# Background schedule of the adaLN modulation and gate products: queue order, accumulator slots and PSUM bank choice across pool lifetimes

A Trainium2 kernel in Tile, reviewed for correctness before it was run.

## The reference

~~~python
import jax, jax.numpy as jnp
from jax import lax
import numpy as np
D_MODEL = 2048
BATCH = 1
SEQ = 512
DEPTH = 1
HEAD_DIM = 128
N_HEADS_A = D_MODEL // 256
N_KV_A = max(1, N_HEADS_A // 4)
N_HEADS_B = D_MODEL // 256
GRID_W = 64
NA_ROWS = 8
NA_COLS = 16
Q_BLOCK = 128
ROPE_THETA = 10000.0
ROPE_AXIS_DIM = HEAD_DIM // 2
D_FF = -(-(8 * D_MODEL) // (3 * 256)) * 256
NORM_EPS = 1e-6
IN_SPLITS = (
    N_HEADS_A * HEAD_DIM,
    N_KV_A * HEAD_DIM,
    N_KV_A * HEAD_DIM,
    N_HEADS_B * HEAD_DIM,
    N_HEADS_B * HEAD_DIM,
    N_HEADS_B * HEAD_DIM,
    D_MODEL,
    D_MODEL,
)
D_IN = sum(IN_SPLITS)
kernel_name = "hybrid_gqa_natten_gated_encoder_block"
def rms_norm(x, w):
    xf = x.astype(jnp.float32)
    y = xf * lax.rsqrt(jnp.mean(xf * xf, axis=-1, keepdims=True) + NORM_EPS)
    return (y * w.astype(jnp.float32)).astype(x.dtype)
def axial_rope_tables(S):
    t = jnp.arange(S, dtype=jnp.int32)
    row = (t // GRID_W).astype(jnp.float32)
    col = (t % GRID_W).astype(jnp.float32)
    inv = ROPE_THETA ** (-jnp.arange(0, ROPE_AXIS_DIM, 2, dtype=jnp.float32) / ROPE_AXIS_DIM)
    ang = jnp.concatenate([row[:, None] * inv[None], col[:, None] * inv[None]], axis=-1)
    return jnp.cos(ang), jnp.sin(ang)
def apply_rope(x, cos, sin):
    xf = x.astype(jnp.float32).reshape(*x.shape[:-1], HEAD_DIM // 2, 2)
    x0, x1 = xf[..., 0], xf[..., 1]
    c = cos[None, :, None, :]
    s = sin[None, :, None, :]
    out = jnp.stack([x0 * c - x1 * s, x0 * s + x1 * c], axis=-1)
    return out.reshape(x.shape).astype(x.dtype)
def global_gqa(q, k, v):
    B, S, HQ, hd = q.shape
    KVH = k.shape[2]
    G = HQ // KVH
    nb = S // Q_BLOCK
    scale = hd ** -0.5
    qb = q.reshape(B, nb, Q_BLOCK, KVH, G, hd).transpose(1, 0, 2, 3, 4, 5)
    def one_block(qblk):
        s = jnp.einsum('bqkgd,bskd->bkgqs', qblk, k).astype(jnp.float32) * scale
        p = jax.nn.softmax(s, axis=-1).astype(v.dtype)
        return jnp.einsum('bkgqs,bskd->bqkgd', p, v)
    o = lax.map(one_block, qb)
    return o.transpose(1, 0, 2, 3, 4, 5).reshape(B, S, HQ * hd)
def neighbourhood_attention(q, k, v, rpb):
    B, S, H, hd = q.shape
    rows = S // GRID_W
    kr = min(NA_ROWS, rows)
    nk = kr * NA_COLS
    nb = S // Q_BLOCK
    scale = hd ** -0.5
    t = jnp.arange(S, dtype=jnp.int32)
    r = t // GRID_W
    col = t % GRID_W
    rs = jnp.clip(r - kr // 2, 0, rows - kr)
    cs = jnp.clip(col - NA_COLS // 2, 0, GRID_W - NA_COLS)
    key_r = rs[:, None, None] + jnp.arange(kr, dtype=jnp.int32)[None, :, None]
    key_c = cs[:, None, None] + jnp.arange(NA_COLS, dtype=jnp.int32)[None, None, :]
    shape3 = (S, kr, NA_COLS)
    idx = (key_r * GRID_W + key_c).reshape(nb, Q_BLOCK, nk)
    rel_r = jnp.broadcast_to(key_r - r[:, None, None] + (NA_ROWS - 1), shape3).reshape(nb, Q_BLOCK, nk)
    rel_c = jnp.broadcast_to(key_c - col[:, None, None] + (NA_COLS - 1), shape3).reshape(nb, Q_BLOCK, nk)
    qb = q.reshape(B, nb, Q_BLOCK, H, hd).transpose(1, 0, 2, 3, 4)
    def one_block(args):
        qblk, ib, rr, rc = args
        kb = k[:, ib]
        vb = v[:, ib]
        bias = rpb[:, rr, rc].astype(jnp.float32)
        s = jnp.einsum('bqhd,bqnhd->bhqn', qblk, kb).astype(jnp.float32) * scale + bias[None]
        p = jax.nn.softmax(s, axis=-1).astype(v.dtype)
        return jnp.einsum('bhqn,bqnhd->bqhd', p, vb)
    o = lax.map(one_block, (qb, idx, rel_r, rel_c))
    return o.transpose(1, 0, 2, 3, 4).reshape(B, S, H * hd)
def setup_inputs(seed: int = 0) -> dict:
    key = jax.random.key(seed)
    ks = jax.random.split(key, 20)
    f32 = jnp.float32
    D = D_MODEL
    def w(k, shape, fan_in):
        return jax.random.normal(k, shape, f32) * (fan_in ** -0.5)
    def gain(k, shape):
        return 1.0 + 0.05 * jax.random.normal(k, shape, f32)
    return {
        "x": jax.random.normal(ks[0], (BATCH, SEQ, D), f32),
        "c": jax.random.normal(ks[1], (BATCH, D), f32),
        "w_ada": w(ks[2], (DEPTH, D, 6 * D), D) * 0.5,
        "b_ada": 0.02 * jax.random.normal(ks[3], (DEPTH, 6 * D), f32),
        "norm1_w": gain(ks[4], (DEPTH, D)),
        "w_in": w(ks[5], (DEPTH, D, D_IN), D),
        "q_norm_w": gain(ks[6], (DEPTH, HEAD_DIM)),
        "k_norm_w": gain(ks[7], (DEPTH, HEAD_DIM)),
        "nat_rpb": 0.1 * jax.random.normal(ks[8], (DEPTH, N_HEADS_B, 2 * NA_ROWS - 1, 2 * NA_COLS - 1), f32),
        "w_oa": w(ks[9], (DEPTH, N_HEADS_A * HEAD_DIM, D), N_HEADS_A * HEAD_DIM),
        "w_ob": w(ks[10], (DEPTH, N_HEADS_B * HEAD_DIM, D), N_HEADS_B * HEAD_DIM),
        "w_out": w(ks[11], (DEPTH, D, D), D),
        "norm2_w": gain(ks[12], (DEPTH, D)),
        "w_ffn_gate": w(ks[13], (DEPTH, D, D_FF), D),
        "w_ffn_up": w(ks[14], (DEPTH, D, D_FF), D),
        "w_ffn_down": w(ks[15], (DEPTH, D_FF, D), D_FF),
        "final_w": gain(ks[16], (D,)),
    }
def reference(x, c, w_ada, b_ada, norm1_w, w_in, q_norm_w, k_norm_w, nat_rpb,
              w_oa, w_ob, w_out, norm2_w, w_ffn_gate, w_ffn_up, w_ffn_down, final_w):
    B, S, D = x.shape
    cos, sin = axial_rope_tables(S)
    offs = np.cumsum(IN_SPLITS)[:-1].tolist()
    c_act = jax.nn.silu(c)
    for l in range(DEPTH):
        mod = c_act @ w_ada[l] + b_ada[l]
        sh1, sc1, g1, sh2, sc2, g2 = [m[:, None, :] for m in jnp.split(mod, 6, axis=-1)]
        h = rms_norm(x, norm1_w[l]) * (1.0 + sc1) + sh1
        proj = h @ w_in[l]
        qa, ka, va, qb, kb, vb, ga, gb = jnp.split(proj, offs, axis=-1)
        qa = qa.reshape(B, S, N_HEADS_A, HEAD_DIM)
        ka = ka.reshape(B, S, N_KV_A, HEAD_DIM)
        va = va.reshape(B, S, N_KV_A, HEAD_DIM)
        qa = apply_rope(rms_norm(qa, q_norm_w[l]), cos, sin)
        ka = apply_rope(rms_norm(ka, k_norm_w[l]), cos, sin)
        ya = global_gqa(qa, ka, va)
        yb = neighbourhood_attention(
            qb.reshape(B, S, N_HEADS_B, HEAD_DIM),
            kb.reshape(B, S, N_HEADS_B, HEAD_DIM),
            vb.reshape(B, S, N_HEADS_B, HEAD_DIM),
            nat_rpb[l])
        merged = jax.nn.sigmoid(ga) * (ya @ w_oa[l]) + jax.nn.sigmoid(gb) * (yb @ w_ob[l])
        x = x + g1 * (merged @ w_out[l])
        h2 = rms_norm(x, norm2_w[l]) * (1.0 + sc2) + sh2
        ff = (jax.nn.silu(h2 @ w_ffn_gate[l]) * (h2 @ w_ffn_up[l])) @ w_ffn_down[l]
        x = x + g2 * ff
    return rms_norm(x, final_w)
_drawn_inputs = setup_inputs
def setup_inputs(seed=0):
    import zlib
    import numpy as np
    out = dict(_drawn_inputs(seed))
    spreads = {}
    factors = {'b_ada': 3.074,
     'norm1_w': 8.0,
     'q_norm_w': 8.0,
     'k_norm_w': 8.0,
     'nat_rpb': 8.0,
     'norm2_w': 3.782}
    for name, (base, spread) in spreads.items():
        noise = np.random.default_rng([zlib.crc32(name.encode()), seed]).standard_normal(out[name].shape)
        drawn = base * np.exp(spread * noise) if base else spread * noise
        out[name] = __import__('jax').numpy.asarray(drawn.astype(out[name].dtype))
    for name, factor in factors.items():
        out[name] = (out[name] * factor).astype(out[name].dtype)
    return out
~~~

## The kernel before

This version deadlocked:

~~~text
DeadlockException: Deadlock detected!
Tile sb_12433 (needed by I-12437, InstTensorTensor from kernel.py::854) is waiting for a slot of tag 'tb' of pool 'wq' (bufs=1); all of that tag's slots are held by sb_12351.
Tile raw_12728 (needed by I-12729, InstDMACopy from kernel.py::115) is waiting for a slot of tag 'raw' (without tag= or offset=, a tile's tag is its name) of pool 'wq' (bufs=1); all of that tag's slots are held by sb_12507.
Tile sa_12512 (needed by I-12514, InstTensorTensor from kernel.py::851) is waiting for a slot of tag 'ta' of pool 'wq' (bufs=2); all of that tag's slots are held by sa_12350, sa_12432.
Tile raw_12834 (needed by I-12835, InstDMACopy from kernel.py::115) is waiting for a slot of tag 'raw' (without tag= or offset=, a tile's tag is its name) of pool 'wp' (bufs=4); all of that tag's slots are held by raw_12622, raw_12624, raw_12730, sa_12506.
Tile mm_12615 (needed by I-12644, InstMatmult from kernel.py::109) is waiting for a slot of tag 'mm' (without tag= or offset=, a tile's tag is its name) of pool 'ps' (bufs=4); all of that tag's slots are held by mm_12012, mm_12013, mm_12014, mm_12015.
If the tiles on a line above must be live at the same time, raise bufs= for their tag or give some of them another tag.
  line 1184, in kernel: with tile.TileContext(nc) as tc:
~~~

Parts that the change does not touch are left out, as marked.

~~~python
import collections
import functools
import itertools
from contextlib import ExitStack
import numpy as np
import concourse.bass as bass
import concourse.tile as tile
from concourse import mybir
from concourse._compat import with_exitstack
from concourse.masks import make_identity
F32 = mybir.dt.float32
F32R = mybir.dt.float32r
AF = mybir.ActivationFunctionType
ALU = mybir.AluOpType
AX = mybir.AxisListType
P = 128
D = 2048
T = 512
NT = T // P
KT = D // P
HD = 128
GRID_W = 64
ROWS = T // GRID_W
WIN = 16
HALF = WIN // 2
DFF = 5632
FT = DFF // P
EPS = 1e-6
SCALE = HD ** -0.5
NEG = -1.0e30
QA, KA, VA, QB, KB, VB, GA, GB = 0, 1024, 1280, 1536, 2560, 3584, 4608, 6656
# ... lines 32 to 65 left out
def encoder_block(ctx: ExitStack, tc, xp, xT, c, w_ada, ada1_w, b_ada, norm1_w, w_in, q_norm_w, k_norm_w, bias,
                  w_oa, w_ob, w_out, norm2_w, w_gate, w_up, w_down, final_w, rope, out):
    nc = tc.nc
    V, S, G = nc.vector, nc.scalar, nc.gpsimd
    const = ctx.enter_context(tc.tile_pool(name="const", bufs=1))
    small = ctx.enter_context(tc.tile_pool(name="small", bufs=4))
    ps = ctx.enter_context(tc.tile_pool(name="ps", bufs=1, space=bass.MemoryType.PSUM))
    edge = ctx.enter_context(tc.tile_pool(name="edge", bufs=1, side="right"))
    edge.tile([P, 56], F32, name="edge")
    wp = tc.alloc_tile_pool(name="wp", bufs=3, side="right")
    io = tc.alloc_tile_pool(name="io", bufs=3, side="right")
    aside = tc.alloc_tile_pool(name="aside", bufs=2, side="right")
# ... lines 78 to 80 left out
    def buffer(tag, shape, dt, first, name=None):
# ... lines 82 to 84 left out
        return (wp if n < first else wq).tile(shape, dt, tag=tag, name=name or tag, bufs=first if n < first else more)
    def restart():
        taken.update({t: -1 - taken[t] for t in ("raw", "whl")})
    def raw_tile(name="raw"):
        return buffer("raw", [P, 1024], F32, wbufs["raw"], name)
# ... lines 90 to 93 left out
    dram = ctx.enter_context(tc.tile_pool(name="dram", bufs=1, space=bass.MemoryType.DRAM))
    def bank(tag):
        return ps.tile([P, 512], F32, tag=tag, name=tag, bufs={"mm": 4, "S": 2, "T": 1, "Y": 1}[tag])
    const.tile([P, 48], F32, name="left_edge")
    ident = const.tile([P, P], F32, name="ident")
    make_identity(nc, ident)
    ones = const.tile([P, P], F32, name="ones")
# ... lines 101 to 104 left out
    def pair(pool, tag, width, bufs):
        return (pool.tile([P, width], F32R, tag=tag + "h", name=tag + "h", bufs=bufs),
                pool.tile([P, width], F32R, tag=tag + "l", name=tag + "l", bufs=bufs))
    def mm3(o, lh, ll, rh, rl, start, stop, **kw):
        nc.tensor.matmul(o, lh, rh, start=start, stop=False, **kw)
        nc.tensor.matmul(o, lh, rl, start=False, stop=False, **kw)
        nc.tensor.matmul(o, ll, rh, start=False, stop=stop, **kw)
    def unit(w, k0, nk, c0, ncol):
        raw = raw_tile()
        r3 = raw[:, :nk * ncol].rearrange("p (k n) -> p k n", k=nk)
        nc.sync.dma_start(r3, w[k0 * P:(k0 + nk) * P, c0:c0 + ncol].rearrange("(k p) n -> p k n", p=P))
        return raw[:, :nk * ncol], r3
    def wsplit(w, k0, nk, c0, ncol, eng=V):
        raw, _ = unit(w, k0, nk, c0, ncol)
        hi, lo = wtiles()
        split(hi[:, :nk * ncol], lo[:, :nk * ncol], raw, eng)
        v = lambda t: t[:, :nk * ncol].rearrange("p (k n) -> p k n", k=nk)
        return v(hi), v(lo)
    bg = []
    later = []
    soon = []
    pace = {"steps": 1}
    paces = []
    mods = []
    mod = {"steps": 0, "due": 0, "bank": "Y"}
    def mod_step():
        while mods:
            try:
                next(mods[0])
                return
            except StopIteration:
                mods.pop(0)
                while len(soon) > 1:
                    soon.pop(0)[1]()
    def pump():
        if paces:
            pace["steps"] = paces.pop(0)
        due = [f for n, f in soon if n <= 0]
        soon[:] = [(n - 1, f) for n, f in soon if n > 0]
        for f in due:
            f()
        if later:
            later.pop(0)()
        for _ in range(pace["steps"]):
            advance()
        mod["due"] += mod["steps"]
        while mod["due"] >= 1:
            mod["due"] -= 1
            mod_step()
    def advance():
        if bg:
            try:
                next(bg[0])
            except StopIteration:
                bg.pop(0)
                advance()
    def form1(ws, c0, g, xs, banks, evac, eng=V):
        nk = 8 // g
        n = len(xs)
        for k0 in range(0, n, nk):
            m = min(nk, n - k0)
# ... lines 166 to 173 left out
        for wi, bs in enumerate(banks):
            for j in range(g):
                evac(wi, j, bs[j])
    def form2(w, c0, xs, evac, r0=0, eng=V, tiles=range(NT), tags=("mm",) * NT):
        n = len(xs)
        banks = {i: bank(tags[i]) for i in tiles}
        for k0 in range(0, n, 2):
            m = min(2, n - k0)
# ... lines 182 to 190 left out
    def rsqrt_mean(ssq, n, width, ms=None, t=None):
        ms = (small.tile([P, 24], F32, tag="ms", name="ms") if ms is None else ms)[:, :width]
        r = small.tile([P, 24], F32, tag="rr", name="rr")[:, :width]
        t = (small.tile([P, 24], F32, tag="rt", name="rt") if t is None else t)[:, :width]
# ... lines 195 to 201 left out
    def square(src, acc):
        junk = io.tile([P, 512], F32, tag="io", name="junk")
        S.activation(junk, src, AF.Square, accum_out=acc)
    def row_rstd(acc):
        ssq = small.tile([P, 1], F32, tag="ssq", name="ssq")
        V.reduce_sum(ssq, acc, axis=AX.X)
        return rsqrt_mean(ssq, D, 1)
    p_x = tc.alloc_tile_pool(name="p_x", bufs=1, side="right")
    vrow = io.tile([P, 512], F32, tag="io", name="vrow")[:112, :P]
# ... lines 211 to 216 left out
    silu = p_x.tile([P, 1], F32, name="silu")
    S.activation(silu, ones[:, 0:1], AF.Silu)
    zero = lambda: p_x.tile([P, 1], F32, tag="zero", name="zero", bufs=1)
    z = zero()
    V.memset(z, 0.0)
    vps = bank("Y")
    nc.tensor.transpose(vps[:, :112], vrow, ident[:112, :112])
    vec = const.tile([P, 112], F32, name="vec")
    cact = const.tile([P, KT], F32, name="cact")
    with tc.high_priority():
        S.activation(cact, vps[:, 0:16], AF.Silu, bias=z)
        z = zero()
        V.memset(z, 0.0)
    V.tensor_copy(vec, vps[:, :112])
    n1, n2 = vec[:, 16:32], vec[:, 32:48]
    b_sh1, b_sc1, b_sh2, b_sc2 = (vec[:, 48 + 16 * i:64 + 16 * i] for i in range(4))
    s1 = const.tile([P, KT], F32, name="s1")
    t1 = const.tile([P, KT], F32, name="t1")
    s2 = const.tile([P, KT], F32, name="s2")
    t2 = const.tile([P, KT], F32, name="t2")
    accp = aside
    def ada_units(cols, w):
        nj = len(cols)
        nk = 1024 // (nj * w)
        for k0 in range(0, KT, nk):
            raw = raw_tile()
            r4 = raw.rearrange("p (k c n) -> p k c n", k=nk, c=nj)
            for j, col in enumerate(cols):
                src = w_ada[k0 * P:(k0 + nk) * P, col:col + w]
                nc.sync.dma_start(r4[:, :, j], src.rearrange("(k p) n -> p k n", p=P))
            yield k0, raw
    def ada_acc(cols, w):
        acc = accp.tile([P, 1024], F32, tag="acc", name="acc", bufs=2)
        n = len(cols) * w
        for k0, raw in ada_units(cols, w):
            for e in range(2):
                sl = slice(e * n, (e + 1) * n)
                S.activation((raw if k0 else acc)[:, sl], raw[:, sl], AF.Copy, scale=cact[:, k0 + e:k0 + e + 1])
            if k0:
                V.tensor_add(acc, acc, raw)
            yield None
        V.tensor_add(acc[:, :n], acc[:, :n], acc[:, n:])
        yield acc
    def ada_done(y, k0, n, s, b_s, nw, t, b_t):
        sl = slice(k0, k0 + n)
        V.tensor_add(s[:, sl], y[:, :n], b_s[:, sl])
        V.tensor_add(t[:, sl], y[:, n:2 * n], b_t[:, sl])
        V.scalar_tensor_tensor(s[:, sl], s[:, sl], 1.0, nw[:, sl], op0=ALU.add, op1=ALU.mult)
    def ada_mod(sh, sc, k0, n, to):
        for acc in ada_acc((sc + k0 * P, sh + k0 * P), n * P):
            if acc is None:
                yield
        def total():
            y = bank(mod["bank"])
            for j in range(2 * n):
                nc.tensor.matmul(y[:, j:j + 1], acc[:, j * P:(j + 1) * P], ones[:, 0:1], start=True, stop=True)
            ada_done(y, k0, n, *to)
        soon.append((1, total))
    def ada_gate(col, q, dst):
        for acc in ada_acc((col + q * 512,), 512):
            if acc is None:
                yield
        def total():
            y = bank(mod["bank"])
            nc.tensor.matmul(y, ones, acc[:, :512], start=True, stop=True)
            o = io.tile([P, 512], F32, tag="io", name="ada_o")
            nc.sync.dma_start(o[0:1, :], b_ada[:, col + q * 512:col + (q + 1) * 512])
            V.tensor_add(o[0:1, :], o[0:1, :], y[0:1, :])
            nc.sync.dma_start(dst[q], o[0:1, :])
        soon.append((1, total))
    def rows(dst, src):
        for q in range(4):
            nc.sync.dma_start(dst[:, q * 512:(q + 1) * 512], src[q].partition_broadcast(P).rearrange("p o d -> p (o d)"))
    p_h = tc.alloc_tile_pool(name="p_h", bufs=1, side="left")
    p_q = tc.alloc_tile_pool(name="p_q", bufs=1, side="left")
    st = lambda dt: p_q.tile([P, 512], dt, tag="st", name="st", bufs=2 * NT)
    q_acc = [st(F32) for _ in range(NT)]
    rp = p_q.tile([P, NT, 2, HD], F32, name="rp")
    g_acc = [p_x.tile([P, T], F32, name=f"g_acc{j}") for j in range(12)]
    xnT = [p_h.tile([P, T], F32, tag=f"h{k}l", name=f"xnT{k}") for k in range(KT)]
    sums = [p_x.tile([P, T], F32, name=f"sq_sum{e}") for e in range(2)]
    for k in range(KT):
# ... lines 299 to 302 left out
        sq = p_x.tile([P, T], F32, tag="sq", name="sq", bufs=4)
# ... lines 304 to 309 left out
    call = p_x.tile([P, D], F32, name="call")
    for q in range(4):
        cb = bank("mm")
        for i in range(NT):
            wide(cb, cact[:, 4 * q + i:4 * q + i + 1], i)
# ... lines 315 to 318 left out
    def token_rstd():
        with tc.high_priority():
            V.tensor_add(sums[0], sums[0], sums[1])
            ssq = bank("T")
            for i in range(NT):
                nc.tensor.matmul(ssq[:, i:i + 1], sums[0][:, i * P:(i + 1) * P], ones[:, 0:1],
                                 start=i == 0, stop=i == NT - 1, skip_group_check=True)
            r = rsqrt_mean(ssq[:, :NT], D, NT, *(p_x.tile([P, 24], F32, tag=t, name=t, bufs=1) for t in ("first", "second")))
            rb = bank(next(turn))
            for i in range(NT):
                wide(rb, r[:, i:i + 1], i)
            rw = p_x.tile([P, T], F32, name="rw")
            S.activation(rw, rb, AF.Copy)
        return rw
    sg_a = [dram.tile([P, T], F32, name=f"sga{j}") for j in range(KT)]
    sg_b = [dram.tile([P, T], F32, name=f"sgb{j}") for j in range(KT)]
    kv_b = [bank("mm") for _ in range(NT)]
    hT = []
    sn = const.tile([P, KT], F32, name="sn")
    V.scalar_tensor_tensor(sn, b_sc1, 1.0, n1, op0=ALU.add, op1=ALU.mult)
    def ada1_part(k, j, y):
        raw = p_x.tile([P, D], F32, tag="raw", name="raw", bufs=3)
# ... lines 341 to 344 left out
                V.tensor_scalar(s1[:, k:k + 1], y, n1[:, k:k + 1], sn[:, k:k + 1], op0=ALU.mult, op1=ALU.add)
            else:
                V.tensor_add(t1[:, k:k + 1], y, b_sh1[:, k:k + 1])
    def ada1(k):
        y = small.tile([P, 2], F32, tag="ada_y", name="ada_y")
        for j in range(2):
            ada1_part(k, j, y[:, j:j + 1])
    def features(k0, k1):
        with tc.high_priority():
            for k in range(k0, k1):
                hf = io.tile([P, T], F32, tag="io", name="hf")
                V.scalar_tensor_tensor(hf, xnT[k], s1[:, k:k + 1], r, op0=ALU.mult, op1=ALU.mult)
                hT.append(pair(p_h, f"h{k}", T, 1))
                hi, lo = hT[k]
                S.activation(hi, hf, AF.Identity, bias=t1[:, k:k + 1])
                V.scalar_tensor_tensor(lo, hf, t1[:, k:k + 1], hi, op0=ALU.add, op1=ALU.subtract)
    A_ENDS, B_ENDS = (0, 1, 2, 4, 8, 12, 16), (0, 2, 6, 10, 14, 16)
    GROUPS = ((QA, q_acc, A_ENDS), (GA, g_acc[:4], A_ENDS), (GA + 512, g_acc[4:8], B_ENDS), (GA + 1024, g_acc[8:], B_ENDS))
    ada1_part(0, 0, p_x.tile([P, 24], F32, tag="first", name="ada_y", bufs=1)[:, 0:1])
    r = token_rstd()
    ada1_part(0, 1, p_x.tile([P, 24], F32, tag="second", name="ada_y", bufs=1)[:, 0:1])
    g1_d, g2_d = ([dram.tile([1, 512], F32, name=f"g{n}d{q}") for q in range(4)] for n in (1, 2))
    mods.extend(ada_mod(3 * D, 4 * D, k, 2, (s2, b_sc2, n2, t2, b_sh2)) for k in range(0, KT, 2))
    mods.extend(ada_gate(2 * D, q, g1_d) for q in range(4))
    mods.extend(ada_gate(5 * D, q, g2_d) for q in range(4))
    for k1 in range(1, KT + 1):
        features(k1 - 1, k1)
        if k1 <= 2 or k1 % 2 == 0:
            a0 = k1 - (1 if k1 <= 2 else 2)
            ks = range(a0, k1)
            hi, lo = wsplit(w_in, a0, len(ks), KA, 512)
            for k in ks:
                for i in range(NT):
                    sl = slice(i * P, (i + 1) * P)
                    nc.tensor.matmul(kv_b[i], hT[k][0][:, sl], hi[:, k - a0], start=k == 0, stop=False)
                    nc.tensor.matmul(kv_b[i], hT[k][0][:, sl], lo[:, k - a0], start=False, stop=False)
                for i in range(NT):
                    sl = slice(i * P, (i + 1) * P)
                    nc.tensor.matmul(kv_b[i], hT[k][1][:, sl], hi[:, k - a0], start=False, stop=k == KT - 1)
        if k1 == KT:
            kv = []
            for i in range(NT):
                kv.append(st(F32))
                S.activation(kv[i], kv_b[i], AF.Copy)
        for c0, accs, ends in GROUPS:
            if k1 not in ends:
# ... lines 391 to 393 left out
            for k in range(a0, k1, 2):
                m = min(2, k1 - k)
                hi, lo = wsplit(w_in, k, m, c0, 512)
                ws.update({k + e: (hi[:, e], lo[:, e]) for e in range(m)})
            for i, acc in enumerate(accs):
                sl = slice(i * P, (i + 1) * P)
                b = bank(next(turn))
                for k in range(a0, k1):
                    (wh, wl), (hh, hl) = ws[k], hT[k]
# ... lines 403 to 418 left out
    def keep_gate(dst):
        def evac(w, j, b):
            o = aside.tile([P, T], F32, tag="as", name="go", bufs=4)
# ... lines 422 to 424 left out
    def gates(dst, base, j0, j1, eng=V):
        for j in range(j0, j1, 2):
            form1([w_in], base + j * P, 2, hT, [[bank("mm"), bank("mm")]], keep_gate(dst[j:]), eng)
    p_a = tc.alloc_tile_pool(name="p_a", bufs=1, side="right")
    nc.sync.dma_start(rp, rope.rearrange("p (i s d) -> p i s d", i=NT, s=2))
    nw = {}
    for nm, w in (("q", q_norm_w), ("k", k_norm_w)):
        nw[nm] = small.tile([P, HD], F32, tag=f"nw{nm}", name=f"nw{nm}", bufs=1)
        nc.sync.dma_start(nw[nm], w.partition_broadcast(P).rearrange("p o d -> p (o d)"))
    def head_ssq(src, nh, acc):
        for h in range(nh):
            junk = io.tile([P, 512], F32, tag="io", name="junk")[:, :HD]
            S.activation(junk, src[:, h * HD:(h + 1) * HD], AF.Square, accum_out=acc[:, h:h + 1])
    def norm_rope(src, nh, i, r, w, dst):
# ... lines 439 to 441 left out
        a, b, rot = (p_a.tile([P, 512], F32, tag="rt", name="rt", bufs=3) for _ in range(3))
# ... lines 443 to 448 left out
        V.tensor_add(a[:, :n], a[:, :n], rot[:, :n])
        tp = bank("T")
        for h in range(nh):
            nc.tensor.transpose(tp[:, h * P:(h + 1) * P], a[:, h * HD:(h + 1) * HD], ident)
# ... lines 453 to 455 left out
    def rstds(srcs, nh):
        ssq = small.tile([P, 16], F32, tag="ssq16", name="ssq16")[:, :NT * nh]
# ... lines 458 to 474 left out
    q = pair(p_a, "q", 4 * T, 1)
    bg.extend([normed(kv, 2, nw["k"], kT), normed(q_acc, 4, nw["q"], q), values()])
    q1 = [st(F32) for _ in range(NT)]
    mod["steps"] = 1
    form2(w_in, QA + 512, hT, lambda i, b: S.activation(q1[i], b, AF.Copy))
    mod["steps"] = 0
    while bg or soon:
        pump()
    y_d = [dram.tile([P, T], F32, name=f"y{h}") for h in range(16)]
    def keep_y(h, yb):
        o = aside.tile([P, T], F32, tag="as", name="yo", bufs=4)
        S.activation(o, yb, AF.Copy)
        nc.scalar.dma_start(y_d[h], o)
    def softmax(pool, src, scale, w, bufs=2, on_act=False):
        mx = small.tile([P, 1], F32, tag="mx", name="mx")
        V.reduce_max(mx, src, axis=AX.X)
        V.tensor_scalar(mx, mx, -scale, None, op0=ALU.mult)
        e = pool.tile([P, 512], F32, tag="e", name="e", bufs=bufs)[:, :w]
        sm = small.tile([P, 1], F32, tag="sm", name="sm")
        S.activation(e, src, AF.Exp, bias=mx, scale=scale, accum_out=sm)
        rs = small.tile([P, 1], F32, tag="rs", name="rs")
# ... lines 496 to 501 left out
    def att_a(h, q, j, kv):
# ... lines 503 to 505 left out
        for i in range(NT):
            if i % 2 == 0:
                pts.append(pair(p_a, "pt", 2 * T, 3))
            sl = slice(j * T + i * P, j * T + (i + 1) * P)
            sc = bank("S")
            mm3(sc, q[0][:, sl], q[1][:, sl], kh, kl, True, True)
            e = softmax(p_a, sc, SCALE, T)
            tp = bank("T")
            for k in range(NT):
                nc.tensor.transpose(tp[:, k * P:(k + 1) * P], e[:, k * P:(k + 1) * P], ident)
            hi, lo = (t.rearrange("p (k q) -> p k q", k=NT)[:, :, i % 2 * P:(i % 2 + 1) * P] for t in pts[-1])
            split(hi, lo, tp.rearrange("p (k q) -> p k q", k=NT))
        yb = bank("Y")
        for n, pt in enumerate(pts):
            ys = yb[:, n * 256:(n + 1) * 256]
# ... lines 521 to 528 left out
    gates(sg_a, GA, 12, 16)
    while bg or soon:
        pump()
    for h in range(4):
# ... lines 533 to 536 left out
    ORDER = (1, 2, 3, 5, 6, 7, 4)
    HALVES = ((1,), (2, 3), (5, 6), (7, 4)), ((1,), (2, 4), (5, 6), (7, 3))
    BANK = {1: "mm", 2: "mm", 3: "mm", 5: "mm", 6: "S", 7: "S", 4: "Y"}
    def half(t, n=2):
        return t.rearrange("p (a q n) -> p a q n", q=2, n=256) if n == 2 else t.rearrange("p (q n) -> p q n", q=2)
    def form_pool(name, side):
        return tc.alloc_tile_pool(name=name, bufs=1, side=side, reuse_waits="tile")
# ... lines 544 to 550 left out
    def wforms(w, k0, c0, turned=False):
# ... lines 552 to 556 left out
        ta = wq.tile([P, 1024], F32, tag="ta", name="ta", bufs=2)
        tb = wq.tile([P, 1024], F32, tag="tb", name="tb", bufs=1)
# ... lines 559 to 570 left out
    def group7(wsrc, xs, order, dst, turned=False, after=None):
        bk = {r: bank(BANK[r]) for r in ORDER}
        for n, s in enumerate(order):
            w = wsrc(s)
            for r in ORDER:
                (wh, wl), (xh, xl) = w[r], xs[s][r]
                for q in range(2):
                    for c in range(2):
                        o = bk[r][:, c * 256:(c + 1) * 256]
                        cs = slice(c * P, (c + 1) * P)
                        first, last = n == 0 and q == 0 and c == 0, n == len(order) - 1 and q == 1
                        if turned:
                            mm3(o, xh[:, q, cs], xl[:, q, cs], wh[:, q], wl[:, q], first, last, skip_group_check=True)
# ... lines 584 to 589 left out
        with tc.high_priority():
            p1 = io.tile([P, 512], F32, tag="io", name="p1").rearrange("p (c n) -> p c n", c=2)
# ... lines 592 to 599 left out
    class Blocks:
        def __init__(self, parts):
            self.parts = parts
        def __getitem__(self, ix):
            part = self.parts[ix[1]]
            return part if len(ix) == 2 else part[:, ix[2]]
    restart()
    wq = form_pool("wq", "right")
    x_in = [form_pool(f"x{s}", "left") for s in range(KT // 4)]
    c_in = form_pool("cin", "right")
    def h_forms(s):
# ... lines 611 to 614 left out
        sa = wq.tile([P, 1024], F32, tag="ta", name="sa", bufs=2)
        sb = wq.tile([P, 1024], F32, tag="tb", name="sb", bufs=1)
# ... lines 617 to 628 left out
        d = {1: plain(0, 0), 7: plain(0, 1), 2: plain(1, 0), 4: plain(1, 1), 3: tuple(half(t, 1) for t in x3)}
        d.update({r: tuple(half(t)[:, n] for t in x56) for n, r in enumerate((5, 6))})
        return d
    hx = {s: h_forms(s) for s in range(KT // 4)}
    quads = lambda t: t.rearrange("p (a t q n) -> p a t q n", a=2, t=2, q=2)
    group_d = {c0: dram.tile([P, 2048], F32, name=f"in{c0}")
               for c0 in (*range(GB + 1024, GB + 2048, 512), *range(QB, GA, 512))}
    mod.update(bank="T", steps=0.5)
    def projected(c0):
        turned = VB <= c0 < GA
        wbufs["at"] = 48 if turned else 16
        c = c_in.tile([P, 2048], F32, tag="c", name="cin", bufs=1)
# ... lines 641 to 650 left out
    for c0 in (GB + 1024, GB + 1536, VB, QB, KB, VB + 512, QB + 512, KB + 512):
        projected(c0)
    mod.update(steps=0, bank="Y")
    while soon:
        pump()
    wbufs["at"] = 0
# ... lines 657 to 663 left out
    p_ml = tc.alloc_tile_pool(name="p_ml", bufs=1, side="left", reuse_waits="tile")
    p_ya = tc.alloc_tile_pool(name="p_ya", bufs=1, side="left", reuse_waits="tile")
    p_b = tc.alloc_tile_pool(name="p_b", bufs=1, side="right", reuse_waits="tile")
    def loaded(src, dst, halves=False):
        r = aside.tile([P, T], F32, tag="as", name="ld", bufs=4)
# ... lines 669 to 674 left out
    KR = [(0, 2), (0, 3), (1, 4), (2, 4)]
    MS = [3 * P, 0, 0, 5 * P]
    def bias_of(h):
        bm = p_b.tile([P, 7 * P], F32, tag="bm", name="bm", bufs=2)
        nc.gpsimd.dma_start(bm, bias[h * P:(h + 1) * P, :])
        return bm
    def att_b(h, q, k, v, vs):
        bm = bias_of(h)
        pt = [t.rearrange("p (k q) -> p k q", k=NT) for t in pair(p_b, "pt", NT * T, 1)]
        for i in range(NT):
            sl = slice(i * P, (i + 1) * P)
            k0, k1 = KR[i]
            w = (k1 - k0) * P
            sc = bank("S")
            ks = slice(k0 * P, k1 * P)
            mm3(sc[:, :w], q[0][:, sl], q[1][:, sl], k[0][:, ks], k[1][:, ks], True, True)
            s = p_b.tile([P, 384], F32, tag="sb", name="sb", bufs=2)[:, :w]
            V.scalar_tensor_tensor(s, sc[:, :w], SCALE, bm[:, MS[i]:MS[i] + w], op0=ALU.mult, op1=ALU.add)
            e = softmax(p_b, s, 1.0, w, 3, True)
            tp = bank("T")
            for j in range(k1 - k0):
                nc.tensor.transpose(tp[:, j * P:(j + 1) * P], e[:, j * P:(j + 1) * P], ident)
            split(pt[0][:, k0:k1, sl], pt[1][:, k0:k1, sl], tp[:, :w].rearrange("p (k q) -> p k q", q=P))
        yb = bank("Y")
        qr = {0: (0, 2), 1: (0, 3), 2: (1, 4), 3: (2, 4)}
        for n, kk in enumerate((1, 2, 0, 3)):
# ... lines 701 to 714 left out
    def gated(src, out):
        def evac(w, j, b):
            g = io.tile([P, T], F32, tag="io", name="g")
            ap, raw_gate = src[j]
            nc.gpsimd.dma_start(g if len(ap.shape) == 2 else g.rearrange("p (t n) -> p t n", t=2), ap)
            if raw_gate:
                S.activation(g, g, AF.Sigmoid)
# ... lines 722 to 728 left out
    for h in range(8):
# ... lines 730 to 733 left out
        ma.append(p_ml.tile([P, 1024], F32, tag=f"m{h}l", name=f"ma{h}", bufs=1))
        form1([w_oa], h * 256, 2, yA, [[bank("mm"), bank("mm")]],
              gated(src_a[2 * h:], lambda j: ma[-1][:, j * 512:(j + 1) * 512]))
    p_ya.release()
    p_b.release()
    p_mh = tc.alloc_tile_pool(name="p_mh", bufs=1, side="left", reuse_waits="tile")
    gpool = tc.alloc_tile_pool(name="gpool", bufs=1, side="left", reuse_waits="tile")
    p_y = tc.alloc_tile_pool(name="p_y", bufs=1, side="right", reuse_waits="tile")
    gate = gpool.tile([P, D], F32, name="gate1")
    accp = gpool
    yB = [attended(8 + h, p_y) for h in range(8)]
    mx = []
    turn = itertools.cycle(("mm", "mm", "S"))
    mod["steps"] = 1
    for n in range(KT // 2):
        tag = next(turn)
        os = [p_y.tile([P, T], F32, tag="o", name="o", bufs=4) for _ in range(2)]
        form1([w_ob], n * 256, 2, yB, [[bank(tag), bank(tag)]], gated(src_b[2 * n:], lambda j: os[j]))
        for e in range(2):
            V.tensor_add(os[e], os[e], ma[n][:, e * 512:(e + 1) * 512])
        mx.append((p_mh.tile([P, 1024], F32R, tag=f"m{n}h", name=f"m{n}h", bufs=1),
                   p_ml.tile([P, 1024], F32R, tag=f"m{n}l", name=f"m{n}l", bufs=1)))
# ... lines 756 to 766 left out
    wq = tc.alloc_tile_pool(name="wq", bufs=1, side="right", reuse_waits="tile")
    x2_d = dram.tile([P, NT, D], F32, name="x2d")
    p_r = tc.alloc_tile_pool(name="p_r", bufs=1, side="right", reuse_waits="tile")
    xc = {cc: p_r.tile([P, NT, 512], F32, tag=f"x{cc}", name=f"x{cc}") for cc in (3, 2)}
    xn = [None, None, xc[2], p_r.tile([P, NT, 512], F32, tag="n3", name="n3")]
    xc.update({cc: p_r.tile([P, NT, 512], F32, tag=f"x{cc}", name=f"x{cc}") for cc in (0, 1)})
    xn[:2] = xc[0], xc[1]
    sq2 = [small.tile([P, 4], F32, tag=f"sq{i}", name=f"sq{i}", bufs=1) for i in range(NT)]
    x3d = xp.rearrange("(i p) d -> p i d", p=P)
    def load_x(cc):
        if cc == 0:
            rows(gate, g1_d)
        nc.sync.dma_start(xc[cc], x3d[:, :, cc * 512:(cc + 1) * 512])
    for cc in range(4):
        later.extend([lambda: None] * (2 if cc == 0 else 3))
        later.append(functools.partial(load_x, cc))
    def residual(cc, g, ssq, eng, x, keep=None):
        cs = slice(cc * 512, (cc + 1) * 512)
        def evac(i, b):
            o = io.tile([P, 512], F32, tag="io", name="ro")
# ... lines 787 to 793 left out
    def w_out_pass(cc, tiles):
        tags = ("mm", "mm", "S", "S") if cc == 0 else ("mm",) * NT
        form2(w_out, cc * 512, mT, lambda i, b: residual(cc, gate, sq2, V if cc == 3 and i % 2 else G,
                                                         lambda i, cc: xc[cc][:, i], x2_d)(i, b), tiles=tiles, tags=tags)
# ... lines 798 to 810 left out
    def h2_part(s, a, t):
        tp = bank(next(turn))
        for q in range(2):
            for c in range(2):
                o = (2 * q + c) * P
                nc.tensor.transpose(tp[:, o:o + P], xn[s][:, 2 * t + c, (2 * a + q) * P:(2 * a + q + 1) * P], ident)
        for q in range(2):
            k = 4 * s + 2 * a + q
            S.activation(feature(s, a, t)[:, q], tp[:, q * 256:(q + 1) * 256].rearrange("p (c n) -> p c n", c=2),
                         AF.Identity, scale=s2[:, k:k + 1], bias=t2[:, k:k + 1])
        split(*(quarter(h, t) for h in mx[2 * s + a]), feature(s, a, t))
    def first_half():
        for _ in range(4):
            yield
        for s in range(4):
            for a in range(2):
                h2_part(s, a, 0)
                yield
    for cc in range(2):
        w_out_pass(cc, range(NT))
    for cc in (2, 3):
        w_out_pass(cc, (0, 1))
    while len(mods) > 4 or soon:
        if len(mods) > 4:
            mod_step()
        pump()
    mod["steps"] = 0
    norm((0, 1))
    bg.append(first_half())
    for cc in (2, 3):
        w_out_pass(cc, (2, 3))
    while bg or soon:
        pump()
    norm((2, 3))
    gpool.release()
    def xsums(s, sa=None, sb=None):
        sa = sa or wq.tile([P, 1024], F32, tag="ta", name="sa", bufs=2)
        sb = sb or wq.tile([P, 1024], F32, tag="tb", name="sb", bufs=1)
        (a11, a21), (a12, a22) = ([feature(s, a, t) for t in range(2)] for a in range(2))
        sa0, sa1, sb0, sb1 = (quarter(w, n) for w in (sa, sb) for n in range(2))
        V.tensor_add(sa0, a21, a22)
        V.tensor_sub(sa1, sa0, a11)
        V.tensor_sub(sb1, a12, sa1)
        V.tensor_sub(sb0, a11, a21)
        return sa, sb
    def xforms(pool, s, sa, sb):
        blk = lambda w, n: w[:, n * 512:(n + 1) * 512].rearrange("p (q n) -> p q n", q=2)
        x56, x3 = pair(pool, "x56", 1024, 1), pair(pool, "x3", 512, 1)
        split(*x56, sa)
        split(*x3, sb[:, 512:])
        split(*(h[:, 512:] for h in mx[2 * s]), sb[:, :512])
        d = {r: tuple(blk(h, n) for h in mx[2 * s + j]) for r, j, n in ((1, 0, 0), (7, 0, 1), (2, 1, 0), (4, 1, 1))}
        d.update({r: tuple(blk(h, n) for h in x56) for n, r in enumerate((5, 6))})
        d[3] = tuple(blk(h, 0) for h in x3)
        return d
    wbufs["at"] = 16
    SU = KT // 4
    FU = FT // 4
    f_x = {s: form_pool(f"f{s}", "left") for s in (2, 3)}
    hx = {}
    ff_d = [dram.tile([P, 2048], F32, name=f"ffd{n}") for n in range(FU)]
    parts = [(s, a) for s in (2, 3, 0, 1) for a in range(2)]
    banks = [bank("mm") for _ in range(4)]
    w0 = {}
    def first_products(s, e, t, first, last):
# ... lines 876 to 891 left out
    for s in (2, 3, 0, 1):
# ... lines 893 to 896 left out
        if s not in f_x:
            sums = {0: xsums(0, raw_tile("sa"), raw_tile("sb")), 1: xsums(1)}
            p_r.release()
            ca = form_pool("ca", "right")
            f_x.update({n: form_pool(f"f{n}", "right") for n in (0, 1)})
            c_p = form_pool("c", "right")
        hx[s] = xforms(f_x[s], s, *(sums[s] if s < 2 else xsums(s)))
    cn = itertools.count()
    def c_tile(dt=F32, name="c"):
        n = next(cn) % 3
        c = (c_p if n else ca).tile([P, 2048], dt, tag=f"c{n}", name=name, bufs=1)
# ... lines 908 to 914 left out
    def first_pairs():
        early[0] = ff_pair(0, 0, [wq.tile([P, 1024], F32R, tag="ta", name=f"e0{t}", bufs=2) for t in "hl"], nc.sync)
# ... lines 917 to 945 left out
    p_s.tile([P, 16], F32, name="s_edge")
    slots = [[p_s.tile([P, n], F32R, tag=f"s{j}{n}", name=f"s{j}") for n in (4096, 3072)] for j in range(2)]
    areas = [p_s.tile([P, 4096 + 64], F32R, tag=f"a{j}", name=f"a{j}") for j in (1, 0)][::-1]
    slots.append([p_e.tile([P, n + 64], F32R, tag=f"s2{n}", name="s2")[:, 16:16 + n] for n in (3072, 4096)][::-1])
    acc_d = [dram.tile([P, NT, 512], F32, name=f"accd{cc}") for cc in range(4)]
    def acc_tile():
        return p_e.tile([P, NT, 512], F32, tag="acc", name="acc", bufs=2)
# ... lines 953 to 966 left out
    def sforms(j, u):
# ... lines 968 to 971 left out
        sa = wq.tile([P, 1024], F32, tag="ta", name="sa", bufs=2)
        sb = wq.tile([P, 1024], F32, tag="tb", name="sb", bufs=1)
# ... lines 974 to 993 left out
    def down_group(cc, ss, cl, acc, behind, lead=(), stir=False):
        c0 = cc * 512
        if lead:
            bk = {r: bank(t) for r, t in ((2, "mm"), (3, "mm"), (1, "mm"), (5, "mm"), (4, "S"), (0, "S"), (6, "Y"), (7, "T"))}
        else:
            bk = {r: bank(BANK[r]) for r in (1, 5, 2, 3, 6, 7, 4)}
            bk[0] = bank("T")
        begun = set()
        tail = [u for u in cl if u not in lead]
# ... lines 1003 to 1035 left out
            behind(u)
            pump()
        p = {r: b.rearrange("p (c n) -> p c n", c=2) for r, b in bk.items()}
        a = [[acc[:, 2 * t:2 * t + 2, f * 256:(f + 1) * 256] for f in range(2)] for t in range(2)]
        with tc.high_priority():
            p1, u1, v1 = (io.tile([P, 512], F32, tag="io", name=n).rearrange("p (c n) -> p c n", c=2) for n in "pqv")
            S.activation(p1, p[1], AF.Copy)
            V.tensor_add(u1, p[6], p1)
            V.tensor_add(a[0][0], a[0][0], p1)
            V.tensor_add(v1, p[7], u1)
            V.tensor_add(a[0][1], a[0][1], u1)
            V.tensor_add(a[0][1], a[0][1], p[5])
            V.tensor_add(a[1][1], a[1][1], v1)
            V.tensor_add(a[1][1], a[1][1], p[5])
            V.tensor_add(a[1][0], a[1][0], v1)
        for u in tail:
            plain(u)
        with tc.high_priority():
            for (t, f), r in (((0, 0), 2), ((0, 1), 3), ((1, 0), 4), ((1, 1), 0)):
                V.tensor_add(a[t][f], a[t][f], p[r])
    xs = FF(0, early, 48)
    accp = p_e
    mod["steps"] = 2
    for cc in range(4):
        o = acc_tile()
        form2(w_down, cc * 512, xs, lambda i, b: S.activation(o[:, i], b, AF.Copy), r0=0,
              tags=("S", "S", "T", "Y") if cc % 2 else ("mm",) * NT)
        nc.gpsimd.dma_start(acc_d[cc], o)
        if cc == 0:
            xs.pairs.pop(0)
            xs.pairs.pop(1)
            bg.extend(sforms(j, 2 + j) for j in range(3))
    while bg or mods or soon:
        pump()
    mod["steps"] = 0
    ahead = {8: {}}
    def spare(cc):
        def behind(u):
            if cc < 2 and u == 3:
                ahead[8][cc] = ff_pair(8, cc, place(1, cc, 0))
            if cc == 3 and u < 4:
                bg.append(sforms(u - 2, u + 4))
        return behind
    cl = {5: {a: ff_pair(5, a, place(0, a, 0)) for a in range(2)}}
    for cc in range(4):
        acc = acc_tile()
        nc.gpsimd.dma_start(acc, acc_d[cc])
# ... lines 1083 to 1085 left out
    xr = p_e.tile([P, 3072 + 64], F32, tag="s23072", name="xr")
    xo = [xr[:, :2048].rearrange("p (i n) -> p i n", i=NT)]
    fl = p_e.tile([P, 4096 + 64], F32R, tag="s24096", name="fl")
    wl = {}
    x2p_d = [dram.tile([P, NT, 512], F32, name=f"x2pd{cc}") for cc in range(3)]
    sq3 = [small.tile([P, 4], F32, tag=f"sq{i}", name=f"sq3{i}", bufs=1) for i in range(NT)]
    def late(cc):
        def behind(u):
            if cc == 0 and u == 8:
                while bg:
                    pump()
            if cc == 1 and u == 6:
                for a in range(2):
                    xl_pairs.append(ff_pair(10, a, [fl[:, a * 2048 + e * 1024:a * 2048 + (e + 1) * 1024] for e in range(2)]))
            if cc == 3 and u == 6:
                xa = p_s.tile([P, 2, NT, 512], F32, tag="s04096", name="xa")
                xb = p_s.tile([P, NT, 512], F32, tag="s03072", name="xb")
                x2.extend((xa[:, 0], xa[:, 1], xb))
            if cc == 3 and u == 7:
                x2.append(p_s.tile([P, NT, 512], F32, tag="s13072", name="xd"))
                gf = p_s.tile([P, 2, D], F32, tag="s14096", name="gf")
                wide2.extend((gf[:, 0], gf[:, 1]))
            if cc == 3 and u == 9:
                for c in range(2):
# ... lines 1110 to 1136 left out
    for cc in range(2, 4):
        wt = p_s.tile([P, 4096 + 64], F32R, tag=f"a{3 - cc}", name=f"w{cc}")
# ... lines 1139 to 1144 left out
    for i in range(NT):
        sl = slice(i * P, (i + 1) * P)
        for cc in range(4):
            b = bank("mm" if i or cc > 1 else "S")
            for k in range(4):
                mm3(b, xs[k][0][:, sl], xs[k][1][:, sl], *wl[cc][k], k == 0, k == 3)
# ... lines 1151 to 1166 left out
def kernel(x, c, w_ada, b_ada, norm1_w, w_in, q_norm_w, k_norm_w, nat_rpb, w_oa, w_ob, w_out, norm2_w,
# ... lines 1168 to 1180 left out
    aps = {n: nc.dram_tensor(f"in_{n}", a.shape, mybir.dt.from_np(a.dtype), kind="ExternalInput").ap()
           for n, a in arrays.items()}
    out = nc.dram_tensor("out_0", (T, D), F32, kind="ExternalOutput").ap()
# ... lines 1184 to 1188 left out
~~~

## The change

The second adaLN shift and scale and both gate vectors are computed as background generators, stepped from `pump()` and by direct `mod_step()` calls while the main matmul passes run. The change puts the four first-gate generators at the head of the queue. It stops the stepping when only the four second-gate generators remain, so that those start after `gpool` has gone and accumulate in `p_e`. The accumulators get their own tag `mac`, two deep early and one deep in the down projection. Each total uses a PSUM bank that the surrounding pass does not hold.

~~~diff
--- before.py
+++ after.py
@@ -125,18 +125,20 @@
     soon = []
     pace = {"steps": 1}
     paces = []
     mods = []
-    mod = {"steps": 0, "due": 0, "bank": "Y"}
+    mod = {"steps": 0, "bufs": 2, "due": 0, "bank": "Y"}
     def mod_step():
         while mods:
             try:
                 next(mods[0])
                 return
             except StopIteration:
                 mods.pop(0)
-                while len(soon) > 1:
+                while len(soon) >= mod["bufs"]:
                     soon.pop(0)[1]()
+                if len(mods) == 4:
+                    return
     def pump():
         if paces:
             pace["steps"] = paces.pop(0)
         due = [f for n, f in soon if n <= 0]
@@ -245,9 +247,9 @@
                 src = w_ada[k0 * P:(k0 + nk) * P, col:col + w]
                 nc.sync.dma_start(r4[:, :, j], src.rearrange("(k p) n -> p k n", p=P))
             yield k0, raw
     def ada_acc(cols, w):
-        acc = accp.tile([P, 1024], F32, tag="acc", name="acc", bufs=2)
+        acc = accp.tile([P, 1024], F32, tag="mac", name="acc", bufs=mod["bufs"])
         n = len(cols) * w
         for k0, raw in ada_units(cols, w):
             for e in range(2):
                 sl = slice(e * n, (e + 1) * n)
@@ -363,10 +365,10 @@
     ada1_part(0, 0, p_x.tile([P, 24], F32, tag="first", name="ada_y", bufs=1)[:, 0:1])
     r = token_rstd()
     ada1_part(0, 1, p_x.tile([P, 24], F32, tag="second", name="ada_y", bufs=1)[:, 0:1])
     g1_d, g2_d = ([dram.tile([1, 512], F32, name=f"g{n}d{q}") for q in range(4)] for n in (1, 2))
+    mods.extend(ada_gate(2 * D, q, g1_d) for q in range(4))
     mods.extend(ada_mod(3 * D, 4 * D, k, 2, (s2, b_sc2, n2, t2, b_sh2)) for k in range(0, KT, 2))
-    mods.extend(ada_gate(2 * D, q, g1_d) for q in range(4))
     mods.extend(ada_gate(5 * D, q, g2_d) for q in range(4))
     for k1 in range(1, KT + 1):
         features(k1 - 1, k1)
         if k1 <= 2 or k1 % 2 == 0:
@@ -829,13 +831,13 @@
     for cc in range(2):
         w_out_pass(cc, range(NT))
     for cc in (2, 3):
         w_out_pass(cc, (0, 1))
+    mod.update(steps=0, due=0)
     while len(mods) > 4 or soon:
         if len(mods) > 4:
             mod_step()
         pump()
-    mod["steps"] = 0
     norm((0, 1))
     bg.append(first_half())
     for cc in (2, 3):
         w_out_pass(cc, (2, 3))
@@ -1054,10 +1056,11 @@
             for (t, f), r in (((0, 0), 2), ((0, 1), 3), ((1, 0), 4), ((1, 1), 0)):
                 V.tensor_add(a[t][f], a[t][f], p[r])
     xs = FF(0, early, 48)
     accp = p_e
-    mod["steps"] = 2
+    mod.update(steps=2, bufs=1)
     for cc in range(4):
+        mod["bank"] = "mm" if cc % 2 else "Y"
         o = acc_tile()
         form2(w_down, cc * 512, xs, lambda i, b: S.activation(o[:, i], b, AF.Copy), r0=0,
               tags=("S", "S", "T", "Y") if cc % 2 else ("mm",) * NT)
         nc.gpsimd.dma_start(acc_d[cc], o)
~~~

## The check

The check is the build for the chip, then a run in the instruction-level simulator with its race detector on. The run must end, and the outputs must be finite and agree with the reference within bounds. The ways it can end:

A. it passes
B. a data race: two accesses to the same memory (SBUF, PSUM or DRAM) that nothing orders, a PSUM bank conflict among them
C. a semaphore race: a wait that different increments can meet, or an increment or clear that is not ordered with a wait and can change what the wait sees
D. deadlock or hang: instructions wait on each other for ever, whether the build finds the cycle, the simulator stops, or the run times out
E. NaN or inf turns up in an output or on the way
F. wrong values: finite, but they differ from the reference by more than the check allows
G. a read of memory that was never written or still holds another tile's data, or an access out of bounds
H. the build refuses the kernel: no space, an operand or instruction that the hardware rules do not allow, or a check of the builder such as low-precision accumulation
I. the chip stops the program with an error

## The review, before the run

**The old cycle.** Each generator yields eight times (`nk = 2`, `KT = 16`) and ends on its ninth `next`. The old `mod_step` popped the finished one and at once called `next` on its successor. When the twelfth ended, the first `g2` gate took an accumulator from `gpool`. `gpool.release()` followed, but that accumulator's remaining uses came in the down phase. Pool `f2` lies on the same side and would wait for it. `xforms(2)` then could not write, which fits the report: `sb_12351` keeps `tb`, and four consecutive `mm` tiles stay held. The new `if len(mods) == 4: return` leaves that gate unstarted.

**Can the stop be passed before the release?** A later call at length 4 would start the gate, so stepping must not go past 96 yields early. Assume one pump per weight block in the omitted lines:
- q1 `form2`: 8 steps.
- `projected`: 8 groups × 4 × 0.5 = 16.
- The `w_ob` loop: 16.
- The w_out passes before the drain: 32.

That is 72, and the 24 direct `mod_step()` calls of the `k1` loop make it 96, leaving none to spare: the twelfth generator ends on the drain loop's first call. `mod.update(steps=0, due=0)` then makes the drain loop's own `mod_step()` the only stepper. The last total sits in `soon` as `(1, total)`, and two pumps emit it. The later w_out passes run with steps 0. Safe on this count.

**First gate.** `rows(gate, g1_d)` is traced on the third pump of the first w_out pass. With g1 first, its fourth generator ends at step 33 and its total runs two pumps later. By the count above that falls inside the first `projected` call. Even at 32 steps on entry to w_out, `due` runs before `later` in the third pump. In the old order those writes came after step 64, behind the read.

**Second modulation.** `s2` and `t2` are complete when the drain loop ends, before `first_half()` reads them in `h2_part`. Safe.

**One accumulator slot in p_e.** `while len(soon) >= mod["bufs"]` with `bufs` = 1 emits the finished total before the next generator starts. The slot is therefore always released by already traced work. With `bufs` = 2 the test equals the old `> 1`. The separate tag also stops these tiles from competing with `acc_tile()`, whose tiles share `p_e`.

**PSUM.** Even `cc` holds four `mm` banks and the total takes `Y`. Odd `cc` holds S, S, T, Y and the total takes `mm`. After `cc = 3` the choice stays `mm`, and those banks have been evacuated. Each gate total is one start-and-stop matmul in its own bank. The Trainium skill's PSUM page says a starting matmul clears the written bits of its own bank only, so open sums elsewhere survive.

**Early totals.** The last of the four first-gate totals now runs during `projected` in bank `T`, the other three before it in bank `Y`, each with an `io` tile. That tile is released by the add and the store, which depend only on work traced earlier. No cycle found.

**Closures and data.** `accp`, `mod["bank"]` and `mod["bufs"]` are read when used. A generator begun in `aside` keeps its tile and finishes on the first `w_ob` pump. Arithmetic and dtypes are unchanged. `g2_d` is complete before the down groups, because `while bg or mods or soon` drains everything.

**Space: the least trusted place.** `mac` adds 4 KiB per partition to `p_e`.
- `p_s` is about 88.6 KiB (28 KiB × 2 + 16.25 KiB × 2 + 64 B).
- `p_e` was 28.5 + 16 = 44.5 KiB and becomes 48.5, so the two need about 137.1 KiB.
- The preceding feed-forward phase needs 64 + 48 + 24 = 136 KiB for `p_ml`/`p_mh`, the four form pools and the c tiles.

The Trainium skill's SBUF page gives about 208 KiB usable. The new sum is about 1.1 KiB above that of the feed-forward phase, which already fitted. With five raw slots, three `ta`/`tb` slots, five split-weight tiles and `dynamic_dma_scratch_size=1024`, an estimated 5.2 KiB was free, so one slot fits and two would not. The split-weight count is in omitted lines.

A second doubt is that the first scheduling stall may have hidden another one in the down phase.

Chances: A 58%, B 3%, C 1%, D 16%, E 2%, F 4%, G 4%, H 11%, I 1%.

Forecast: A

## The result

The version passed the check. It also gave the right result on a Trainium2 chip.

## Why

**What the earlier run decides.** The version before the change stopped at the build with a deadlock over slots. The listed tiles place it in the loop `for s in (2, 3, 0, 1)`. In numerical order, `sa_12350`/`sb_12351` fit the first `xsums` call (s = 2) and `sa_12432`/`sb_12433` the second. `sa_12506`/`sb_12507` fit the `raw_tile` pair for s = 0, and `sa_12512` the call for s = 1.

The first holder, `sb_12351`, comes earlier in the code than its waiter `sb_12433`. It is free only once `xforms` for s = 2 has split it, partly into `x3` of pool `f2`.

**Why that split could be stuck.** Pool `f2` is opened on the left side after `gpool.release()`. Suppose a second-gate accumulator was taken from `gpool`. In code order, that accumulator's first use comes first, then the release, then the `f2` writes, then the accumulator's remaining steps in the down phase. The `f2` write would wait for steps that stand later, and those need `raw` slots already held by `sa_12506`, `sb_12507` and others. This fits the report, but the report names neither `gpool` nor `f2`, so it remains an inference.

**What keeps the second gates out of `gpool`.** Two edits are needed together:
- `if len(mods) == 4: return` stops `mod_step` from starting the next generator when the twelfth ends.
- `mod.update(steps=0, due=0)` before the drain loop stops `pump()` from stepping. The loop goes on while `soon` holds the last total, at length 4. With steps still 1, a pump there would call `next(mods[0])` and start a gate in `gpool`. That variant was not run.

The loop's own guard, `if len(mods) > 4`, covers the drain loop's own call.

**The first gate.** `load_x(0)` is the third entry of `later` and calls `rows(gate, g1_d)`. With the g1 generators first, the fourth ends on step 33. With the 24 direct `mod_step()` calls of the `k1` loop and the 8 steps of the q1 `form2` before it, that is the second pump of the first `projected` call, well before `w_out`. In the old order g1 would begin after step 64, and the read would be traced before the write. Fixing only the deadlock could have exposed that read; this was not run.

**One slot in `p_e`.** `while len(soon) >= mod["bufs"]` with `bufs` 1 emits the finished total before the successor takes its accumulator. Had the test stayed at `> 1`, the next accumulator would have waited for a total that stands later in the code, and `raw` tiles could have filled up behind it; this was not run. The tag `mac` keeps these tiles away from `acc_tile()`, which uses `acc` in the same pool.

**The total's bank.** Odd passes hold S, S, T and Y, and `mod["bank"] = "mm" if cc % 2 else "Y"` picks a free one. The closure reads `mod["bank"]` when it runs, so a total queued in one pass uses the bank of the pass that emits it. With `Y` throughout, a total in an odd pass would have waited for that pass's own evacuation.

**Space.** The extra 4 KiB slot in `p_e` fits, since the build went through.

**Not settled.** The edits in the five hunks were run only together, so which of them were necessary is reasoning. The count of 96 steps before the drain rests on one pump per weight block and on the 24 direct `mod_step()` calls of the `k1` loop. The margin in SBUF is an estimate.

## On a chip

A simulator pass by itself leaves open what the memory holds when a run starts: the Trainium skill's PSUM page says that data and written bits persist from earlier kernels on the core. The changed gate totals do not depend on it, because each is a single matmul with `start=True, stop=True`. The reported right result on a Trainium2 chip agrees, though it says nothing about timing.

## The review in hindsight

The forecast was right. The step that decided it was following the twelfth generator's end: "The new `if len(mods) == 4: return` leaves that gate unstarted", joined with the remark that steps 0 make the drain loop's own call the only stepper. The one-slot argument and the bank choice per pass were also closed by lines of code.

One thing was thin. The account of the old cycle names only the fall-through in `mod_step`. With that closed, the old drain loop would still have had a second route: `pump()` stepped with steps 1 while `soon` was not empty at length 4. The review used the edit that closes this route without saying that the route would start a gate even with the new return in place.

The step count and the SBUF sum were marked as resting on assumptions. The build settled that the space suffices, and the doubt about a second stall hidden behind the first was answered by the pass.

## What to carry to other kernels

When background generators allocate from a pool that is chosen when each first steps, check every call that can start the next one before the pool is released: the fall-through after one ends, and any stepping inside a drain loop. With a single accumulator slot, check that its last reader stands in the code before the next accumulator's first write. A background product also needs a PSUM bank that the surrounding pass does not hold, so compare its tag with each pass's tags. When the queue order changes, recount where each result is written against where it is read.
